# A change to a kernel

A Trainium2 kernel in raw Bass. Each change is traced through the code before it is run; then its result is given, and at the end why.

## The inputs

From the reference program:

~~~python
D_MODEL = 1024
BATCH = 1
SEQ = 256
DEPTH = 2
MIX_WIDTH = D_MODEL
HEAD_DIM = 64
ATTN_WIDTH = D_MODEL // 2
N_Q_HEADS = ATTN_WIDTH // HEAD_DIM
N_KV_HEADS = N_Q_HEADS // 4
KV_WIDTH = N_KV_HEADS * HEAD_DIM
WINDOW = 128
BLOCK = 128
ROPE_THETA = 500000.0
ROPE_DIM = HEAD_DIM // 4
CONV_WIDTH = D_MODEL // 4
CONV_K = 3
POOL_WIDTH = D_MODEL // 4
POOL_WINDOWS = (2, 4, 8, 16)
POOL_GROUP = POOL_WIDTH // len(POOL_WINDOWS)
IN_WIDTH = ATTN_WIDTH + 2 * KV_WIDTH + 3 * CONV_WIDTH + POOL_WIDTH
IN_SPLITS = (ATTN_WIDTH,
             ATTN_WIDTH + KV_WIDTH,
             ATTN_WIDTH + 2 * KV_WIDTH,
             ATTN_WIDTH + 2 * KV_WIDTH + CONV_WIDTH,
             ATTN_WIDTH + 2 * KV_WIDTH + 2 * CONV_WIDTH,
             ATTN_WIDTH + 2 * KV_WIDTH + 3 * CONV_WIDTH)
PEER_HEADS = 8
PEER_NKEYS = 128
PEER_EXPERTS = PEER_NKEYS * PEER_NKEYS
PEER_QDIM = 256
PEER_TOPK = 16
PEER_CHUNK = 128
EPS = 1e-6
MASK_VALUE = -1e30
RMS_EPS = 1e-6
Q_BLOCK = 128
def setup_inputs(seed=0):
    out = dict(first_inputs(seed))
    for name, value in second_inputs(seed + 1).items():
        if name != "x":
            out[name + "_2"] = value
    return out
def setup_inputs(seed=0):
    import zlib
    import numpy as np
    out = dict(_drawn_inputs(seed))
    spreads = {}
    factors = {'norm1_g': 3.192,
     'norm2_g': 20.043,
     'q_norm_g': 8.0,
     'k_norm_g': 8.0,
     'attn_sink': 8.0,
     'mla_q_norm_2': 5.907,
     'mla_kv_norm_2': 2.963,
     'pool_scale': 2.942,
     'rel_bias_2': 3.349,
     'norm_mix_post_2': 6.021,
     'norm_mlp_pre_2': 5.667,
     'norm_mlp_post_2': 6.268,
     'diff_lambda_2': 6.849,
     'diff_subln_2': 8.0}
    for name, (base, spread) in spreads.items():
        noise = np.random.default_rng([zlib.crc32(name.encode()), seed]).standard_normal(out[name].shape)
        drawn = base * np.exp(spread * noise) if base else spread * noise
        out[name] = __import__('jax').numpy.asarray(drawn.astype(out[name].dtype))
    for name, factor in factors.items():
        out[name] = (out[name] * factor).astype(out[name].dtype)
    return out
~~~

## The kernel

This version passes the check below. Parts that the changes do not touch are left out, as marked.

~~~python
from contextlib import ExitStack
import numpy as np
import concourse.bass as bass
from concourse import mybir
F32 = mybir.dt.float32
F32R = mybir.dt.float32r
I32 = mybir.dt.int32
U32 = mybir.dt.uint32
ALU = mybir.AluOpType
ACT = mybir.ActivationFunctionType
X = mybir.AxisListType.X
P = 128
D = 1024
S = 256
T = S // P
KD = D // P
DEPTH = 2
EPS = 1e-6
NEG = -1e30
HD = 64
QW, KVW, CW, PW = 512, 128, 256, 256
QKH = (QW + KVW) // HD
PH, PK = 8, 16
NKEYS = 128
PLACES = 2
HALVES = ((0, 0), (0, 1), (1, 0))
TOKG = 4
STEP = 8
POOLQ = 2
DH, MH, LH = 4, 4, 8
NOPE, ROPE2, VD = 64, 32, 64
LQ = NOPE + ROPE2
QR, KVR = 256, 128
FF = 4096
NB = 3
BW = 512
BUCKETS = 32
GC = D // 512
TWO_PI_HI = 6.28125
TWO_PI_MID = 0.0019340515136718750
TWO_PI_LO = 2 * np.pi - TWO_PI_HI - TWO_PI_MID
ARENA = 39424
N_CONSTS = 7
ROUND_MAGIC = 1.5 * 2 ** 23
class Ring:
    def __init__(self, full, free, uses, per_full=1):
        self.full, self.free, self.per_full = full, free, per_full
        self.at, self.per, self.base = {}, {}, {}
        n, base = len(full), 0
        for block, names in uses.items():
            assert len(names) % n == 0, (block, len(names), n)
            self.base[block], self.per[block] = base, len(names) // n
            base += DEPTH * self.per[block]
            for i, name in enumerate(names):
                self.at[block, name] = (i % n, i // n)
    def buf(self, block, name):
        return self.at[block, name][0]
    def count(self, block, l, name):
        return self.base[block] + l * self.per[block] + self.at[block, name][1] + 1
    def free_at(self, block, l, name):
        return self.free[self.buf(block, name)], self.count(block, l, name)
    def full_at(self, block, l, name, more=0):
        return self.full[self.buf(block, name)], (self.count(block, l, name) + more) * self.per_full
    def emptied_at(self, block, l, name):
        return self.free[self.buf(block, name)], self.count(block, l, name) + 1
    def full_sem(self, block, name):
        return self.full[self.buf(block, name)]
    def free_sem(self, block, name):
        return self.free[self.buf(block, name)]
class Signal:
    def __init__(self, sem, a=0, b=0, step=1, primed=0):
        self.sem, self.step, self.primed = sem, step, primed
        self.per = {"a": a, "b": b}
        self.base = {"a": 0, "b": DEPTH * a}
    def at(self, block, l, k):
        return self.sem, (self.base[block] + l * self.per[block] + k) * self.step + self.primed
    def two_before(self, block, l, k):
        return self.sem, self.base[block] + l * self.per[block] + k
class Region:
    def __init__(self, tensor, start=0):
        self.t, self.at = tensor, start
    def take(self, *shape):
        n = int(np.prod(shape))
        v = self.t[:, self.at:self.at + n]
        self.at += n
        if len(shape) == 2:
            v = v.rearrange("p (a b) -> p a b", a=shape[0])
        elif len(shape) == 3:
            v = v.rearrange("p (a b c) -> p a b c", a=shape[0], b=shape[1])
        elif len(shape) == 4:
            v = v.rearrange("p (a b c d) -> p a b c d", a=shape[0], b=shape[1], c=shape[2])
        return v
def spread(ap, axis, n):
    v = ap.unsqueeze(axis)
    shape = list(v.shape)
    shape[axis] = n
    return v.broadcast_to(shape)
SLABS = {
# ... lines 99 to 104 left out
ACCS = {
# ... lines 106 to 110 left out
         + [f"up{i}" for i in range(8)] + ["dn0", "dn1"],
}
TURNS = {
    "a": [f"h1_{i}" for i in range(4)] + ["keys", "q0", "q1", "k"] + [f"pv{g}" for g in range(4)]
         + ["mix0", "mix1"] + [f"h2_{i}" for i in range(4)] + ["pairs0", "pairs1"],
    "b": [f"h_{i}" for i in range(4)] + [f"pv{g}" for g in range(4)] + ["cq", "ckv", "pv4", "pv5"]
         + [f"qm{i}" for i in range(4)] + [f"km{i}" for i in range(4)] + [f"pv{g}" for g in range(6, 10)]
         + [f"bt{i}" for i in range(6)] + [f"mx_{i}" for i in range(4)] + [f"hm_{i}" for i in range(4)],
}
PROBS = {
    "a": [f"pt{g}_{i}" for g in range(4) for i in range(2)],
    "b": [f"pt{g}_{i}" for g in range(10) for i in range(2)],
}
SLAB_ENDS = {
    "a": {},
    "b": {"misc": "misc1", "uq": "uq1", "ukv": "ukv1", "br0": "br0_1", "br1": "br1_1", "br2": "br2_1", "dn7": "dn1"},
}
def two_blocks(nc, io, out):
    ctx = ExitStack()
    with ctx:
        def sem(name):
            return ctx.enter_context(nc.semaphore(name))
        def sb(name, shape, dt=F32):
            return ctx.enter_context(nc.sbuf_tensor(name, shape, dt))
        acc = ctx.enter_context(nc.psum_tensor("acc", [P, 2, 4, S], F32))
        prob_ps = ctx.enter_context(nc.psum_tensor("prob_ps", [P, 2, 512], F32))
        turn_ps = ctx.enter_context(nc.psum_tensor("turn_ps", [P, 2, 512], F32))
        y_ps = acc[:].rearrange("p b (n x) s -> p b n (x s)", n=2)
        slabs = Ring([sem("slab_full0"), sem("slab_full1")], [None, None], SLABS, per_full=32)
        accs = Ring([sem("acc_full0"), sem("acc_full1")], [sem("acc_free0"), sem("acc_free1")], ACCS)
        turns = Ring([sem("turn_full0"), sem("turn_full1")], [sem("turn_free0"), sem("turn_free1")], TURNS)
# ... lines 142 to 176 left out
        wt_ready = Signal(sem("wt_ready"), a=NKEYS)
        v_used = Signal(sem("v_used"), a=NKEYS)
        u_in = [Signal(sem(f"u_in{q}"), a=NKEYS // PLACES, step=16) for q in range(PLACES)]
        v_in = [Signal(sem(f"v_in{q}"), a=NKEYS // PLACES, step=16) for q in range(PLACES)]
        y_full = Signal(sem("y_full"), a=1)
        layer_done = Signal(sem("layer_done"), a=1, b=1)
        down_used = Signal(sem("down_used"), b=8)
        lam_dot = Signal(sem("lam_dot"), b=1)
        lam_exp = Signal(sem("lam_exp"), b=1)
        relu_done = Signal(sem("relu_done"), b=8)
        u_ready = Signal(sem("u_ready"), b=8)
        t5_in = sem("t5_in")
        t5_row = sem("t5_row")
        t5_kept = sem("t5_kept")
        t5_out = sem("t5_out")
        t5_skew = sem("t5_skew")
        t5_flip = sem("t5_flip")
        t5_done = sem("t5_done")
        stored = sem("stored")
        passed = {e: sem(f"passed_{e}") for e in ("sp", "pe", "dve", "pool")}
# ... lines 197 to 200 left out
        with ExitStack() as first:
            arena, slab, hT = (first.enter_context(nc.sbuf_tensor(n, shape, F32)) for n, shape in
                               (("arena", [P, ARENA]), ("slab", [P, 2, 4096]), ("hT", [P, KD, S])))
        with ExitStack() as second:
            def half(name, shape, dt=F32R):
                return second.enter_context(nc.sbuf_tensor(name, shape, dt))
# ... lines 207 to 243 left out
        G = Region(arena).take(NKEYS, S)
# ... lines 245 to 288 left out
        assert rc.at <= ARENA, rc.at
        rd = Region(arena)
        bn = rd.take(T, D)
        wpre, wpost, wmpre, wmpost = rd.take(D), rd.take(D), rd.take(D), rd.take(D)
        subln = rd.take(P)
        cqg, ckvg = rd.take(QR), rd.take(KVR)
        dlam = rd.take(4, HD)
        bias = rd.take(8, T, S)
        causal = rd.take(T, S)
        qk4 = Region(arena, rd.at)
        dqT, dkT, mqT, mkT = (rd.take(4, S) for _ in range(4))
        qmT, kmT = qk4.take(LH, S), qk4.take(LH, S)
        dv, mv = rd.take(T, 512), rd.take(T, 512)
        cc = rd.take(T, 416)
        g_at = rd.at
        gates = rd.take(T, NB * D)
        uT_at = g_at
        q_at = rd.at
        qn = rd.take(T, LH * LQ)
        kv = rd.take(T, LH * 128)
        kf = rd.take(T, LH * LQ)
        brT = Region(arena, q_at).take(12, S)
        uT = Region(arena, uT_at).take(FF // P, S)
        ob = rd.take(T, NB * BW)
        smb = rd.take(2, 4, S)
        pTb = rd.take(2, 4, 2, P)
        bt = rd.take(T, 512)
        bt2 = rd.take(T, 256)
        cqT, ckvT = rd.take(2, S), rd.take(S)
        assert rd.at <= ARENA, rd.at
        skewed = Region(arena, q_at).take(8, T, S)
        flip = Region(arena, g_at).take(P)
        onehot = Region(arena, g_at + 128).take(512)
        relb = Region(arena, g_at + 640).take(8)
        t5row = Region(arena, g_at + 704).take(512)
        t5_dram = nc.dram_tensor("t5_rows", [8, 512], F32).ap()
        def qpair(t, j):
            return z[:, t, j * P:j * P + P]
        def acc_nat(b, n=512):
            return acc[:, b].rearrange("p (t x) s -> p t (x s)", t=2)[:, :, 0:n]
        def t5_bank(h):
            return acc[:, h % 2, 0:2].rearrange("p x s -> p (x s)")
        def turn_blocks(b):
            return turn_ps[:, b].rearrange("p (k s) -> p k s", k=2)
# ... lines 333 to 354 left out
        def sm_of(block):
            return sm if block == "a" else smb
        def pT_of(block):
            return pT if block == "a" else pTb
        def slab_at(name, block):
            return slab[:, slabs.buf(block, name), :]
        def wait_slab_free(sp, block, l, i):
            names = SLABS[block]
            if i >= 2:
                lay, prev, blk = l, names[i - 2], block
            elif block == "a":
                return
            else:
                return
            if prev.startswith("dn") and prev not in SLAB_ENDS[blk]:
                sp.wait_ge(*down_used.at(blk, lay, int(prev[2:]) + 1))
            else:
                sp.wait_ge(*accs.full_at(blk, lay, SLAB_ENDS[blk].get(prev, prev)))
            sp.sem_inc(passed["sp"], 1)
        def load_halves(sp, block, name, halves):
            for dst, src in halves:
                sp.dma_start(dst, src).then_inc(slabs.full_sem(block, name), 16)
        def columns(block, name, w, n0, n):
            dst = slab_at(name, block).rearrange("p (k n) -> p k n", k=KD)[:, :, 0:n]
            src = w.rearrange("(k p) n -> p k n", p=P)[:, :, n0:n0 + n]
            return [(dst[:, 4 * i:4 * i + 4], src[:, 4 * i:4 * i + 4]) for i in range(2)]
        def rows512(block, name, w):
            dst = slab_at(name, block).rearrange("p (k n) -> p k n", k=4)
            src = w.rearrange("(k p) n -> p k n", p=P)
            return [(dst[:, 2 * i:2 * i + 2], src[:, 2 * i:2 * i + 2]) for i in range(2)]
        def slabs_a(sp, l):
# ... lines 386 to 397 left out
            v = io["peer_v"][l].rearrange("(n p) d -> n p d", p=P)
            sp.wait_ge(*accs.full_at("a", l, "wq2"))
            sp.sem_inc(passed["sp"], 1)
            for q in range(PLACES):
                sp.dma_start(expert_u[:, q], u[q]).then_inc(u_in[q].sem, 16)
                sp.dma_start(expert_v[:, q], v[q]).then_inc(v_in[q].sem, 16)
            def next_u(i, q):
                sp.wait_ge(*ut_full.at("a", l, i - 1))
                sp.sem_inc(passed["sp"], 1)
                sp.dma_start(expert_u[:, q], u[i]).then_inc(u_in[q].sem, 16)
            def next_v(i, q):
                sp.wait_ge(*v_lo.at("a", l, i - 1))
                sp.sem_inc(passed["sp"], 1)
                sp.dma_start(expert_v[:, q], v[i]).then_inc(v_in[q].sem, 16)
            next_u(2, 0)
            with sp.Fori(0, NKEYS // 2 - 2) as it:
                for q in range(2):
                    next_u(it * 2 + (3 + q), (3 + q) % 2)
                    next_v(it * 2 + (2 + q), q)
            next_u(NKEYS - 1, 1)
            next_v(NKEYS - 2, 0)
            next_v(NKEYS - 1, 1)
        def slabs_b(sp, l):
            w = io["w_in_2"][l]
            cols = {"dq": 0, "dk": 512, "dv": 1024, "mq": 1536, "mk": 2048, "mv": 2560, "misc": 3072}
            for i, name in enumerate(SLABS["b"]):
                wait_slab_free(sp, "b", l, i)
                if name in cols:
                    halves = columns("b", name, w, cols[name], 416 if name == "misc" else 512)
                elif name == "uq":
                    dst = slab_at(name, "b")[:, 0:2 * 768].rearrange("p (k n) -> p k n", k=2)
                    src = io["mla_w_uq_2"][l].rearrange("(k p) n -> p k n", p=P)
                    halves = [(dst[:, k], src[:, k]) for k in range(2)]
                elif name == "ukv":
                    dst = slab_at(name, "b")
                    src = io["mla_w_ukv_2"][l]
                    halves = [(dst[:, 512 * k:512 * k + 512], src[:, 512 * k:512 * k + 512]) for k in range(2)]
                elif name.startswith("g"):
                    halves = columns("b", name, w, 3488 + 512 * int(name[1:]), 512)
                elif name.startswith("br"):
                    halves = rows512("b", name, io["w_branch_2"][l][int(name[2:])])
                elif name.startswith("wo"):
                    halves = columns("b", name, io["w_out_2"][l], 512 * int(name[2:]), 512)
                elif name.startswith("up"):
                    halves = columns("b", name, io["w_up_2"][l], 512 * int(name[2:]), 512)
                else:
                    j = int(name[2:])
                    halves = rows512("b", name, io["w_down_2"][l][512 * j:512 * j + 512, :])
                load_halves(sp, "b", name, halves)
        block_ = ctx.enter_context(nc.Block())
        @block_.sync
        def _(sp):
            sp.dma_start(x[:], io["x"][0].rearrange("(t p) d -> p t d", p=P)).then_inc(x_in, 16)
            with sp.Fori(0, DEPTH) as l:
                slabs_a(sp, l)
                sp.wait_ge(*v_used.at("a", l, NKEYS))
                sp.sem_inc(passed["sp"], 1)
            with sp.Fori(0, DEPTH) as l:
                slabs_b(sp, l)
                sp.wait_ge(*accs.full_at("b", l, "dn0"))
                sp.wait_ge(*accs.full_at("b", l, "dn1"))
                sp.sem_inc(passed["sp"], 1)
            sp.wait_ge(*layer_done.at("b", DEPTH - 1, 1))
            sp.dma_start(out[0].rearrange("(t p) d -> p t d", p=P), x[:]).then_inc(stored, 16)
            sp.wait_ge(stored, 16)
        @block_.tensor
        def _(pe):
            def matmul_nat(dst, lhs, w, name, block, k_of, n, ks=KD, t_only=T, start=True, stop=True):
                for t in range(t_only):
                    for k in range(ks):
                        ins = pe.matmul(dst[:, t, 0:n], lhs[:, k, t * P:t * P + P], w(k),
                                        start=start and k == 0, stop=stop and k == ks - 1)
                return ins
            def w8(block, name):
                v = slab_at(name, block).rearrange("p (k n) -> p k n", k=KD)
                return lambda k, a=0, n=512: v[:, k, a:a + n]
            def gemm_nat(block, l, use, name=None, a=0, n=512, lhs=None):
                name = name or use
                w = w8(block, name)
                pe.wait_ge(*slabs.full_at(block, l, name))
                pe.wait_ge(*accs.free_at(block, l, use))
                dst = acc_nat(accs.buf(block, use))
                matmul_nat(dst, hT if lhs is None else lhs, lambda k: w(k, a, n), name, block, None, n)\
                    .then_inc(accs.full_sem(block, use), 1)
            def columns_T(dst, w, lhs, a):
                for k in range(KD):
                    ins = pe.matmul(dst, w(k, a, P), lhs[:, k, :], start=(k == 0), stop=(k == KD - 1))
                return ins
            def gemm_T(block, l, use):
                w = w8(block, use)
                pe.wait_ge(*slabs.full_at(block, l, use))
                pe.wait_ge(*accs.free_at(block, l, use))
                for j in range(4):
                    ins = columns_T(acc[:, accs.buf(block, use), j, :], w, hT, j * P)
                ins.then_inc(accs.full_sem(block, use), 1)
            def turn(block, l, use, blocks, rows=P):
                pe.wait_ge(*turns.free_at(block, l, use))
                b = turns.buf(block, use)
                for i, src in enumerate(blocks):
                    ins = pe.transpose(turn_ps[0:rows, b, i * P:i * P + P], src, ident[:])
                ins.then_inc(turns.full_sem(block, use), 1)
            def turn_rows(block, l, prefix, src, chunks=KD):
                for g in range(chunks // 2):
                    turn(block, l, f"{prefix}{g}",
                         [src[:, t, (2 * g + c) * P:(2 * g + c + 1) * P] for c in range(2) for t in range(T)])
            def wait_turned(block, l, *uses):
                for u in uses:
                    pe.wait_ge(*turns.emptied_at(block, l, u))
            def score(block, l, g):
                d = group(block, g)
                use = f"sc{g}"
                pe.wait_ge(*accs.free_at(block, l, use))
                b = accs.buf(block, use)
                for hh in range(2):
                    for t in range(T):
                        ins = pe.matmul(acc[:, b, 2 * hh + t, :], d["q"](hh, t), d["k"](hh), start=True, stop=True)
                ins.then_inc(accs.full_sem(block, use), 1)
            def turn_probs(block, l, g):
                p = sm_of(block)[:, g % 2]
                pe.wait_ge(*p_ready.at(block, l, g + 1))
                for i in range(2):
                    use = f"pt{g}_{i}"
                    pe.wait_ge(*probs.free_at(block, l, use))
                    for u in range(2):
                        for kt in range(2):
                            ins = pe.transpose(prob_ps[:, probs.buf(block, use), (2 * u + kt) * P:(2 * u + kt + 1) * P],
                                               p[:, 2 * i + u, kt * P:kt * P + P], ident[:])
                    ins.then_inc(probs.full_sem(block, use), 1)
# ... lines 526 to 624 left out
                def route(c):
                    pe.wait_ge(*accs.emptied_at("a", l, f"wq{c}"))
                    pe.wait_ge(*accs.free_at("a", l, f"s{c}"))
                    b = accs.buf("a", f"s{c}")
                    for t in range(T):
                        for j in range(4):
                            ins = pe.matmul(acc[:, b, 2 * t + j // 2, (j % 2) * P:(j % 2) * P + P],
                                            pqT[:, c % 2, j, t * P:t * P + P], keysT[:, j % 2, :],
                                            start=True, stop=True)
                    ins.then_inc(accs.full_sem("a", f"s{c}"), 1)
# ... lines 635 to 654 left out
                def turn_u(i, m):
                    u = expert_u[:, m % 2]
                    pe.wait_ge(*u_in[m % 2].at("a", l, i // 2 + 1 if isinstance(i, int) else loop_var[0] * 2 + (3 + m // 2)))
                    if not (isinstance(i, int) and i == 0):
                        pe.wait_ge(*ut_act.at("a", l, i))
                        pe.wait_ge(*ut_dve.at("a", l, i))
                    for k in range(KD):
                        ins = pe.transpose(turn_ps[:, k // 4, (k % 4) * P:(k % 4 + 1) * P], u[:, k * P:k * P + P], ident[:])
                    ins.then_inc(ut_full.sem, 1)
                loop_var = [None]
                def activations(i, m):
                    pe.wait_ge(*ut_act.at("a", l, i + 1))
                    pe.wait_ge(*ut_dve.at("a", l, i + 1))
                    if not (isinstance(i, int) and i < 2):
                        pe.wait_ge(*gelu_done.at("a", l, i - 1))
                    for k in range(KD):
                        for n, (uh, hh) in enumerate(HALVES):
                            ins = pe.matmul(prob_ps[:, m % 2, 0:S], utr[:, m % 2, uh, k * P:k * P + P], hTr[:, hh, k, :],
                                            start=(k == 0 and n == 0), stop=(k == KD - 1 and n == 2))
                    ins.then_inc(am_full.sem, 1)
# ... lines 675 to 720 left out
            with pe.Fori(0, DEPTH) as l:
# ... lines 722 to 775 left out
                for i in range(2):
# ... lines 777 to 779 left out
                    for t in range(T):
                        ins = pe.matmul(dst[:, t, :], ckvT[:, t * P:t * P + P], wkv[:, 512 * i:512 * i + 512],
                                        start=True, stop=True)
                    ins.then_inc(accs.full_sem("b", use), 1)
                gemm_nat("b", l, "g2")
                pe.wait_ge(*qk_ready.at("b", l, 3))
# ... lines 786 to 813 left out
                for c in range(NB):
                    wait_turned("b", l, f"bt{2 * c}", f"bt{2 * c + 1}")
                    pe.wait_ge(*slabs.full_at("b", l, f"br{c}"))
                    w = slab_at(f"br{c}", "b").rearrange("p (k n) -> p k n", k=4)
                    for n in range(GC):
                        use = f"br{c}_{n}"
                        pe.wait_ge(*accs.free_at("b", l, use))
                        dst = acc_nat(accs.buf("b", use))
                        for t in range(T):
                            for k in range(4):
                                ins = pe.matmul(dst[:, t, :], brT[:, 4 * c + k, t * P:t * P + P],
                                                w[:, k, 512 * n:512 * n + 512], start=(k == 0), stop=(k == 3))
                        ins.then_inc(accs.full_sem("b", use), 1)
                pe.wait_ge(*mix_ready.at("b", l, 4))
                turn_rows("b", l, "mx_", bn)
                wait_turned("b", l, "mx_2", "mx_3")
                gemm_nat("b", l, "wo0")
                gemm_nat("b", l, "wo1")
                pe.wait_ge(*h_ready.at("b", l, 2))
                turn_rows("b", l, "hm_", bn)
                wait_turned("b", l, "hm_2", "hm_3")
                for i in range(8):
                    gemm_T("b", l, f"up{i}")
                pe.wait_ge(*accs.free_at("b", l, "dn0"))
                pe.wait_ge(*accs.free_at("b", l, "dn1"))
                for j in range(8):
                    pe.wait_ge(*slabs.full_at("b", l, f"dn{j}"))
                    pe.wait_ge(*u_ready.at("b", l, j + 1))
                    w = slab_at(f"dn{j}", "b").rearrange("p (k n) -> p k n", k=4)
                    for n in range(GC):
                        dst = acc_nat(accs.buf("b", f"dn{n}"))
                        for t in range(T):
                            for k in range(4):
                                ins = pe.matmul(dst[:, t, :], uT[:, 4 * j + k, t * P:t * P + P],
                                                w[:, k, 512 * n:512 * n + 512],
                                                start=(j == 0 and k == 0), stop=(j == 7 and k == 3))
                        if j == 7:
                            ins.then_inc(accs.full_sem("b", f"dn{n}"), 1)
                    if j < 7:
                        ins.then_inc(down_used.sem, 1)
                pe.drain().then_inc(down_used.sem, 1)
        def keep_turned(eng, block, l, use, dst, rows=P, n=512):
            eng.wait_ge(*turns.full_at(block, l, use))
            src = turn_ps[0:rows, turns.buf(block, use), 0:n]
            if len(dst.shape) == 3:
                src = src.rearrange("p (k s) -> p k s", k=dst.shape[1])
            copy(eng, dst, src).then_inc(turns.free_sem(block, use), 1)
        def copy(eng, dst, src):
            return eng.copy(dst, src) if eng is nc.scalar else eng.tensor_copy(dst, src)
        def keep_probs(eng, block, l, g, i):
            use = f"pt{g}_{i}"
            eng.wait_ge(*probs.full_at(block, l, use))
            dst = pT_of(block)[:, g % 2, 2 * i:2 * i + 2].rearrange("p u k s -> p (u k s)")
            copy(eng, dst, prob_ps[:, probs.buf(block, use), :]).then_inc(probs.free_sem(block, use), 1)
        @block_.scalar
        def _(act):
            act = nc.scalar
            def load(sem, dst, src):
                act.dma_start(dst, src).then_inc(sem, 16)
            def wide(row, n):
                return row.unsqueeze(0).broadcast_to([P, n])
            def keep_acc(block, l, use, *pairs):
                act.wait_ge(*accs.full_at(block, l, use))
                for dst, src in pairs[:-1]:
                    act.copy(dst, src)
                act.copy(*pairs[-1]).then_inc(accs.free_sem(block, use), 1)
            def nat(block, use, n=512):
                return acc_nat(accs.buf(block, use), n)
            def whole(block, use):
                return acc[:, accs.buf(block, use)]
            def exps(block, l, g):
                act.wait_ge(*sm_ready.at(block, l, g + 1))
                s = sm_of(block)
                if block == "a":
                    act.activation(esink[:, g % 2], esink[:, g % 2], ACT.Exp)
                for u in range(4):
                    ins = act.activation(s[:, g % 2, u], s[:, g % 2, u], ACT.Exp, bias=nm[:, g % 2, u:u + 1],
                                         accum_out=den[:, g % 2, u:u + 1])
                ins.then_inc(p_ready.sem, 1)
# ... lines 893 to 952 left out
                def wq_kept(c):
                    keep_acc("a", l, f"wq{c}", (pqT[:, c % 2], whole("a", f"wq{c}")))
                def s_kept(c):
                    src = whole("a", f"s{c}").rearrange("p (t x) s -> p t (x s)", t=2)
                    keep_acc("a", l, f"s{c}", (scores[:, :, 4 * c:4 * c + 4].rearrange("p t b k -> p t (b k)"), src))
# ... lines 958 to 972 left out
                def u_high(i, m):
                    act.wait_ge(*ut_full.at("a", l, i + 1))
                    act.copy(utr[:, m % 2, 0], turn_ps[:].rearrange("p b s -> p (b s)")).then_inc(ut_act.sem, 1)
                def gelu(i, m):
                    act.wait_ge(*am_full.at("a", l, i + 1))
                    if not (isinstance(i, int) and i < 2):
                        act.wait_ge(*wt_ready.at("a", l, i - 1))
                    act.activation(ga[:, m % 2, :], prob_ps[:, m % 2, 0:S], ACT.Gelu).then_inc(gelu_done.sem, 1)
                def v_high(i, m, place):
                    act.wait_ge(*v_in[m % 2].at("a", l, place + 1))
                    if not (isinstance(i, int) and i == 0):
                        act.wait_ge(*v_used.at("a", l, i))
                    act.copy(vr[:, 0], expert_v[:, m % 2]).then_inc(v_hi.sem, 1)
# ... lines 986 to 1012 left out
            with act.Fori(0, DEPTH) as l:
# ... lines 1014 to 1026 left out
                def gate_kept(i):
                    use = f"g{i}"
                    act.wait_ge(*accs.full_at("b", l, use))
                    act.activation(gates[:, :, 512 * i:512 * i + 512], nat("b", use), ACT.Tanh, scale=0.5)\
                        .then_inc(accs.free_sem("b", use), 1)
                keep_acc("b", l, "dq", (dqT, whole("b", "dq")))
                keep_acc("b", l, "dk", (dkT, whole("b", "dk")))
# ... lines 1034 to 1038 left out
                keep_probs(act, "b", l, 1, 0)
                act.wait_ge(*turns.full_at("b", l, "pv0"))
                exps("b", l, 2)
                keep_acc("b", l, "mk", (mkT, whole("b", "mk")))
# ... lines 1043 to 1072 left out
                keep_probs(act, "b", l, 8, 0)
                exps("b", l, 9)
                keep_probs(act, "b", l, 9, 0)
                for c in range(NB):
                    keep_turned(act, "b", l, f"bt{2 * c}", brT[:, 4 * c:4 * c + 2])
                for g in (0, 2):
                    keep_turned(act, "b", l, f"mx_{g}", hT[:, 2 * g:2 * g + 2, :])
                for n in range(GC):
                    keep_acc("b", l, f"wo{n}", (bn[:, :, 512 * n:512 * n + 512], nat("b", f"wo{n}")))
                for g in (0, 2):
                    keep_turned(act, "b", l, f"hm_{g}", hT[:, 2 * g:2 * g + 2, :])
                for i in range(8):
                    use = f"up{i}"
                    act.wait_ge(*accs.full_at("b", l, use))
                    if i >= 2:
                        act.wait_ge(*u_ready.at("b", l, i - 1))
                    act.activation(smb[:, i % 2], whole("b", use), ACT.Relu).then_inc(accs.free_sem("b", use), 1)
                for n in range(GC):
                    keep_acc("b", l, f"dn{n}", (bn[:, :, 512 * n:512 * n + 512], nat("b", f"dn{n}")))
                act.wait_ge(*layer_done.at("b", l, 1))
        @block_.gpsimd
        def _(pool):
            def inverse_roots(block, l, k, n):
                nc.gpsimd.wait_ge(*var_ready.at(block, l, k))
                nc.gpsimd.tensor_tensor(rstd[:, 0:n], var[:, 0:n], neghalf[:, 0:n], ALU.pow).then_inc(rstd_ready.sem, 1)
            nc.gpsimd.wait_ge(consts_in, 16 * N_CONSTS)
            with nc.gpsimd.Fori(0, DEPTH) as l:
                for k, n in enumerate((T, T * QKH, T)):
                    inverse_roots("a", l, k + 1, n)
                nc.gpsimd.wait_ge(*turns.emptied_at("a", l, "pairs0"))
                nc.gpsimd.sem_inc(passed["pool"], 1)
                with nc.gpsimd.Fori(0, S // TOKG // STEP) as it:
                    nc.gpsimd.tensor_copy(second_keys, pairsT[:, 1, bass.ds(it * (STEP * TOKG), STEP * TOKG)])
                    nc.gpsimd.drain()
                    for j in range(STEP):
                        n = it * STEP + j
                        nc.gpsimd.wait_ge(*gates_full.two_before("a", l, n + 1))
                        nc.gpsimd.sem_inc(passed["pool"], 1)
                        for q in range(POOLQ):
                            tok = j * TOKG + q
                            ins = nc.gpsimd.tensor_scalar(rows[:, j % 2, 1, q, :], iota[:], second_keys[:, tok:tok + 1],
                                                          None, ALU.is_equal)
                        ins.then_inc(plain_rows.sem, 1)
                    nc.gpsimd.drain()
            with nc.gpsimd.Fori(0, DEPTH) as l:
                for k, n in enumerate((T, 2 * T, T * DH, T, T, T)):
                    inverse_roots("b", l, k + 1, n)
        @block_.vector
        def _(dve_):
            dve = nc.vector
            def mean_squares(rows, scratch, n, at=0):
                for t in range(T):
                    ins = dve.tensor_tensor_reduce(scratch[:, t], rows[:, t], rows[:, t], 1.0 / n, EPS, ALU.mult,
                                                   ALU.add, var[:, at + t:at + t + 1])
                return ins
            def square_means(sq, rows, heads, n, at=0):
                dve.tensor_tensor(sq, rows, rows, ALU.mult)
                dve.drain()
                dve.tensor_reduce(var[:, at:at + heads].rearrange("p (t h) -> p t h", t=T),
                                  sq.rearrange("p t (h e) -> p t h e", e=n), X, ALU.add)
                dve.drain()
                return dve.tensor_scalar(var[:, at:at + heads], var[:, at:at + heads], 1.0 / n, EPS, ALU.mult, ALU.add)
            def scaled(block, l, k, dst, rows, gain):
                dve.wait_ge(*rstd_ready.at(block, l, k))
                for t in range(T):
                    ins = dve.scalar_tensor_tensor(dst[:, t], rows[:, t], rstd[:, t:t + 1], gain, ALU.mult, ALU.mult)
                return ins
            def modulated(block, l, k, gain, shift):
                mean_squares(x, hn, D).then_inc(var_ready.sem, 1)
                scaled(block, l, k, hn, x, gain)
                dve.drain()
                dve.tensor_tensor(hn[:, :, :], hn[:, :, :], spread(shift, 1, T), ALU.add).then_inc(h_ready.sem, 1)
            def rotate(heads1, heads2, cos, sin, tmp):
                n = heads1.shape[2]
                c, s = spread(cos, 2, n), spread(sin, 2, n)
                dve.tensor_tensor(tmp[0], heads1, c, ALU.mult)
                dve.tensor_tensor(tmp[1], heads2, s, ALU.mult)
                dve.tensor_tensor(tmp[2], heads2, c, ALU.mult)
                dve.tensor_tensor(tmp[3], heads1, s, ALU.mult)
                dve.drain()
                dve.tensor_tensor(heads1, tmp[0], tmp[1], ALU.subtract)
                return dve.tensor_tensor(heads2, tmp[2], tmp[3], ALU.add)
# ... lines 1155 to 1176 left out
            def sums(block, l, g):
                dve.wait_ge(*p_ready.at(block, l, g + 1))
                if block == "a":
                    dve.tensor_tensor(den[:, g % 2], den[:, g % 2], esink[:, g % 2], ALU.add)
                    dve.drain()
                dve.reciprocal(rden[:, g % 2], den[:, g % 2])
                keep_probs(dve, block, l, g, 1)
# ... lines 1184 to 1391 left out
                def u_low(i, m):
                    dve.wait_ge(*ut_act.at("a", l, i + 1))
                    dve.tensor_tensor(utr[:, m % 2, 1], turn_ps[:].rearrange("p b s -> p (b s)"),
                                      utr[:, m % 2, 0].bitcast(F32), ALU.subtract).then_inc(ut_dve.sem, 1)
                def weighted(i, m):
                    dve.wait_ge(*gelu_done.at("a", l, i + 1))
                    row = G[:, i, :] if isinstance(i, int) else G[:, bass.ds(i, 1), :].rearrange("p a s -> p (a s)")
                    g = ga[:, m % 2, :]
                    dve.tensor_tensor(g, g, row, ALU.mult)
                    dve.drain()
                    dve.tensor_copy(wtr[:, m % 2, 0], g)
                    dve.drain()
                    dve.tensor_tensor(wtr[:, m % 2, 1], g, wtr[:, m % 2, 0].bitcast(F32), ALU.subtract)\
                        .then_inc(wt_ready.sem, 1)
                def v_low(i, m):
                    dve.wait_ge(*v_hi.at("a", l, i + 1))
                    dve.tensor_tensor(vr[:, 1], expert_v[:, m % 2], vr[:, 0].bitcast(F32), ALU.subtract)\
                        .then_inc(v_lo.sem, 1)
# ... lines 1410 to 1436 left out
            with dve.Fori(0, DEPTH) as l:
# ... lines 1438 to 1519 left out
                for c in range(NB):
                    for n in range(GC):
                        use, cols = f"br{c}_{n}", slice(512 * n, 512 * n + 512)
                        dve.wait_ge(*accs.full_at("b", l, use))
                        if c == 0 and n == 0:
                            dve.wait_ge(*accs.emptied_at("b", l, "g5"))
                        gcol = gates[:, :, c * D + 512 * n:c * D + 512 * n + 512]
                        for t in range(T):
                            ins = dve.scalar_tensor_tensor(bt[:, t], gcol[:, t], 1.0, acc_nat(accs.buf("b", use))[:, t],
                                                           ALU.add, ALU.mult)
                        ins.then_inc(accs.free_sem("b", use), 1)
                        dve.drain()
                        for t in range(T):
# ... lines 1533 to 1539 left out
                def add_normed(k, gain):
                    btf = bt.rearrange("p t e -> p (t e)")
                    for t in range(T):
                        dve.tensor_tensor_reduce(btf, bn[:, t], bn[:, t], 1.0 / D, EPS, ALU.mult, ALU.add, var[:, t:t + 1])
                        dve.drain()
                    dve.drain().then_inc(var_ready.sem, 1)
                    dve.wait_ge(*rstd_ready.at("b", l, k))
                    for t in range(T):
                        dve.scalar_tensor_tensor(bn[:, t], bn[:, t], rstd[:, t:t + 1], gain, ALU.mult, ALU.mult)
                    dve.drain()
                    return dve.tensor_tensor(x[:], x[:], bn[:, :, :], ALU.add)
                for g in (1, 3):
                    keep_turned(dve, "b", l, f"mx_{g}", hT[:, 2 * g:2 * g + 2, :])
                dve.wait_ge(*accs.emptied_at("b", l, "wo0"))
                dve.wait_ge(*accs.emptied_at("b", l, "wo1"))
                add_normed(4, wpost)
                dve.drain()
                mean_squares(x, bn, D).then_inc(var_ready.sem, 1)
                scaled("b", l, 5, bn, x, wmpre).then_inc(h_ready.sem, 1)
                for g in (1, 3):
                    keep_turned(dve, "b", l, f"hm_{g}", hT[:, 2 * g:2 * g + 2, :])
                for i in range(8):
                    dve.wait_ge(*accs.emptied_at("b", l, f"up{i}"))
                    dve.tensor_tensor(uT[:, 4 * i:4 * i + 4], smb[:, i % 2], smb[:, i % 2], ALU.mult).then_inc(u_ready.sem, 1)
                dve.wait_ge(*accs.emptied_at("b", l, "dn0"))
                dve.wait_ge(*accs.emptied_at("b", l, "dn1"))
                add_normed(6, wmpost).then_inc(layer_done.sem, 1)
                dve.drain()
def constants():
    tok = np.arange(S)
    rel = tok[:, None] - tok[None, :]
    def tiles(m):
        return np.ascontiguousarray(m.reshape(T, P, S).transpose(1, 0, 2)).astype(np.float32)
# ... lines 1573 to 1598 left out
def kernel(**inputs):
# ... lines 1600 to 1602 left out
    arrays, io = {}, {}
    for name, a in {**inputs, **constants()}.items():
        a = np.ascontiguousarray(a)
        arrays[f"in_{name}"] = a
        io[name] = nc.dram_tensor(f"in_{name}", a.shape, mybir.dt.from_np(a.dtype), kind="ExternalInput").ap()
    out = nc.dram_tensor("out_x", (1, S, D), F32, kind="ExternalOutput").ap()
# ... lines 1609 to 1612 left out
~~~

## The check

Each version is built for the chip and then run in the instruction-level simulator with its race detector on. The run must end, and the outputs must be finite and agree with the reference within bounds. A version can fail by a data race, a semaphore race, a deadlock, NaN or inf, wrong values, a read of memory that it has not written, or a refusal by the build. The simulator fills memory that was never written with NaN and refuses most reads of bytes that still belong to an earlier tile. The race detector takes semaphore waits and drains, with what follows from them, as order. Queue order serves between TensorE's matmuls and transposes, except in the row-tile case below; on another engine it does not order a compute instruction's write after an earlier compute instruction's read, whatever the distance. It also counts as data races, when nothing orders them, two engines on one PSUM bank and 32-partition quadrant, reads included; two matmuls from different row tiles of one tiling mode into one bank and quadrant; and two Pool instructions in which different Q7 cores both read or both write the same 16 partitions, the cores being counted from each operand's start partition. A wait on an engine's compute instruction covers its earlier compute instructions. Most reads of SBUF or PSUM bytes last written under another tensor's name are refused, padding included.

## Change 1, to the kernel above

~~~diff
--- before.py
+++ after.py
@@ -117,6 +117,7 @@
          + [f"qm{i}" for i in range(4)] + [f"km{i}" for i in range(4)] + [f"pv{g}" for g in range(6, 10)]
          + [f"bt{i}" for i in range(6)] + [f"mx_{i}" for i in range(4)] + [f"hm_{i}" for i in range(4)],
 }
+MLP = SLABS["b"][-16:]
 PROBS = {
     "a": [f"pt{g}_{i}" for g in range(4) for i in range(2)],
     "b": [f"pt{g}_{i}" for g in range(10) for i in range(2)],
@@ -183,7 +184,10 @@
         down_used = Signal(sem("down_used"), b=8)
         lam_dot = Signal(sem("lam_dot"), b=1)
         lam_exp = Signal(sem("lam_exp"), b=1)
-        relu_done = Signal(sem("relu_done"), b=8)
+        hm_hi = Signal(sem("hm_hi"), b=4)
+        mlp_hi = Signal(sem("mlp_hi"), b=32)
+        mlp_lo = Signal(sem("mlp_lo"), b=32)
+        mlp_half = Signal(sem("mlp_half"), b=15)
         u_ready = Signal(sem("u_ready"), b=8)
         t5_in = sem("t5_in")
         t5_row = sem("t5_row")
@@ -295,7 +299,8 @@
         dlam = rd.take(4, HD)
         bias = rd.take(8, T, S)
         causal = rd.take(T, S)
-        qk4 = Region(arena, rd.at)
+        qk_at = rd.at
+        qk4 = Region(arena, qk_at)
         dqT, dkT, mqT, mkT = (rd.take(4, S) for _ in range(4))
         qmT, kmT = qk4.take(LH, S), qk4.take(LH, S)
         dv, mv = rd.take(T, 512), rd.take(T, 512)
@@ -308,14 +313,30 @@
         kv = rd.take(T, LH * 128)
         kf = rd.take(T, LH * LQ)
         brT = Region(arena, q_at).take(12, S)
-        uT = Region(arena, uT_at).take(FF // P, S)
         ob = rd.take(T, NB * BW)
         smb = rd.take(2, 4, S)
         pTb = rd.take(2, 4, 2, P)
+        relu_b = Region(arena, rd.at - 2048).take(2, 4, S)
+        hi_at = rd.at
         bt = rd.take(T, 512)
         bt2 = rd.take(T, 256)
         cqT, ckvT = rd.take(2, S), rd.take(S)
         assert rd.at <= ARENA, rd.at
+        with ExitStack() as third:
+            def place(name, *shape, dt=F32R):
+                return third.enter_context(nc.sbuf_tensor(name, [P, *shape], dt))
+            place("beside_weights", qk_at, dt=F32)
+            w_hi01 = place("w_hi01", 2, 2048)
+            hm_hi_r = place("hm_hi_r", KD, S)
+            place("beside_tokens", uT_at - qk_at - 6144, dt=F32)
+            uTr = place("uTr", 2, FF // P, S)
+            place("beside_relu", hi_at - uT_at - 2 * (FF // P) * S, dt=F32)
+            w_hi2 = place("w_hi2", 2048)
+            place("beside_high", ARENA - hi_at - 2048, dt=F32)
+            slab_lo = place("slab_lo", 2, 4096)
+            hm_lo_r = place("hm_lo_r", KD, S)
+        w_hi = [w_hi01[:, 0], w_hi01[:, 1], w_hi2[:]]
+        hm_r = [hm_hi_r, hm_lo_r]
         skewed = Region(arena, q_at).take(8, T, S)
         flip = Region(arena, g_at).take(P)
         onehot = Region(arena, g_at + 128).take(512)
@@ -417,11 +438,31 @@
             next_u(NKEYS - 1, 1)
             next_v(NKEYS - 2, 0)
             next_v(NKEYS - 1, 1)
+        def mlp_raw(name, where=slab):
+            ks = KD if name.startswith("up") else 4
+            v = where[:, slabs.buf("b", name), :].rearrange("p (k n) -> p k n", k=ks)
+            n = v.shape[2] // 2
+            return lambda h: v[:, :, n * h:n * h + n]
+        def mlp_source(name, l):
+            if name.startswith("up"):
+                src, a, n = io["w_up_2"][l], 512 * int(name[2:]), 256
+            else:
+                src, a, n = io["w_down_2"][l][512 * int(name[2:]):512 * int(name[2:]) + 512, :], 0, 512
+            src = src.rearrange("(k p) n -> p k n", p=P)
+            return lambda h: src[:, :, a + n * h:a + n * h + n]
+        def mlp_high(u):
+            return w_hi[u % 3].rearrange("p (k n) -> p k n", k=KD if u < 16 else 4)
+        def mlp_operand(u, part):
+            return mlp_high(u) if part == 0 else mlp_raw(MLP[u // 2], slab_lo)(u % 2)
         def slabs_b(sp, l):
             w = io["w_in_2"][l]
             cols = {"dq": 0, "dk": 512, "dv": 1024, "mq": 1536, "mk": 2048, "mv": 2560, "misc": 3072}
             for i, name in enumerate(SLABS["b"]):
-                wait_slab_free(sp, "b", l, i)
+                if name in MLP[2:]:
+                    sp.wait_ge(*mlp_half.at("b", l, MLP.index(name) - 1))
+                    sp.sem_inc(passed["sp"], 1)
+                else:
+                    wait_slab_free(sp, "b", l, i)
                 if name in cols:
                     halves = columns("b", name, w, cols[name], 416 if name == "misc" else 512)
                 elif name == "uq":
@@ -438,12 +479,15 @@
                     halves = rows512("b", name, io["w_branch_2"][l][int(name[2:])])
                 elif name.startswith("wo"):
                     halves = columns("b", name, io["w_out_2"][l], 512 * int(name[2:]), 512)
-                elif name.startswith("up"):
-                    halves = columns("b", name, io["w_up_2"][l], 512 * int(name[2:]), 512)
+                if name[:2] in ("up", "dn"):
+                    s = MLP.index(name)
+                    dst, src = mlp_raw(name), mlp_source(name, l)
+                    sp.dma_start(dst(0), src(0)).then_inc(slabs.full_sem("b", name), 16)
+                    if s >= 2:
+                        wait_slab_free(sp, "b", l, i)
+                    sp.dma_start(dst(1), src(1)).then_inc(slabs.full_sem("b", name), 16)
                 else:
-                    j = int(name[2:])
-                    halves = rows512("b", name, io["w_down_2"][l][512 * j:512 * j + 512, :])
-                load_halves(sp, "b", name, halves)
+                    load_halves(sp, "b", name, halves)
         block_ = ctx.enter_context(nc.Block())
         @block_.sync
         def _(sp):
@@ -833,24 +877,38 @@
                 turn_rows("b", l, "hm_", bn)
                 wait_turned("b", l, "hm_2", "hm_3")
                 for i in range(8):
-                    gemm_T("b", l, f"up{i}")
+                    use = f"up{i}"
+                    pe.wait_ge(*accs.free_at("b", l, use))
+                    for h in range(2):
+                        u = 2 * i + h
+                        pe.wait_ge(*mlp_lo.at("b", l, u + 1))
+                        for j in range(2):
+                            for k in range(KD):
+                                for n, (wp, hp) in enumerate(HALVES):
+                                    ins = pe.matmul(acc[:, accs.buf("b", use), 2 * h + j, :],
+                                                    mlp_operand(u, wp)[:, k, j * P:j * P + P], hm_r[hp][:, k, :],
+                                                    start=(k == 0 and n == 0), stop=(k == KD - 1 and n == 2))
+                        ins.then_inc(*((accs.full_sem("b", use), 1) if h else (mlp_half.sem, 1)))
                 pe.wait_ge(*accs.free_at("b", l, "dn0"))
                 pe.wait_ge(*accs.free_at("b", l, "dn1"))
                 for j in range(8):
-                    pe.wait_ge(*slabs.full_at("b", l, f"dn{j}"))
                     pe.wait_ge(*u_ready.at("b", l, j + 1))
-                    w = slab_at(f"dn{j}", "b").rearrange("p (k n) -> p k n", k=4)
                     for n in range(GC):
+                        u = 16 + 2 * j + n
+                        pe.wait_ge(*mlp_lo.at("b", l, u + 1))
                         dst = acc_nat(accs.buf("b", f"dn{n}"))
                         for t in range(T):
                             for k in range(4):
-                                ins = pe.matmul(dst[:, t, :], uT[:, 4 * j + k, t * P:t * P + P],
-                                                w[:, k, 512 * n:512 * n + 512],
-                                                start=(j == 0 and k == 0), stop=(j == 7 and k == 3))
+                                for m, (wp, up) in enumerate(HALVES):
+                                    ins = pe.matmul(dst[:, t, :], uTr[:, up, 4 * j + k, t * P:t * P + P],
+                                                    mlp_operand(u, wp)[:, k, :], start=(j == 0 and k == 0 and m == 0),
+                                                    stop=(j == 7 and k == 3 and m == 2))
                         if j == 7:
                             ins.then_inc(accs.full_sem("b", f"dn{n}"), 1)
-                    if j < 7:
-                        ins.then_inc(down_used.sem, 1)
+                        elif n == 0:
+                            ins.then_inc(mlp_half.sem, 1)
+                        else:
+                            ins.then_inc(down_used.sem, 1)
                 pe.drain().then_inc(down_used.sem, 1)
         def keep_turned(eng, block, l, use, dst, rows=P, n=512):
             eng.wait_ge(*turns.full_at(block, l, use))
@@ -1079,14 +1137,32 @@
                     keep_turned(act, "b", l, f"mx_{g}", hT[:, 2 * g:2 * g + 2, :])
                 for n in range(GC):
                     keep_acc("b", l, f"wo{n}", (bn[:, :, 512 * n:512 * n + 512], nat("b", f"wo{n}")))
-                for g in (0, 2):
-                    keep_turned(act, "b", l, f"hm_{g}", hT[:, 2 * g:2 * g + 2, :])
-                for i in range(8):
-                    use = f"up{i}"
-                    act.wait_ge(*accs.full_at("b", l, use))
-                    if i >= 2:
-                        act.wait_ge(*u_ready.at("b", l, i - 1))
-                    act.activation(smb[:, i % 2], whole("b", use), ACT.Relu).then_inc(accs.free_sem("b", use), 1)
+                def slab_high(i):
+                    act.wait_ge(*slabs.full_at("b", l, MLP[i]))
+                    for u in (2 * i, 2 * i + 1):
+                        if u >= 3:
+                            before = MLP[(u - 3) // 2]
+                            if (u - 3) % 2 == 0:
+                                act.wait_ge(*mlp_half.at("b", l, (u - 3) // 2 + 1))
+                            elif before.startswith("up"):
+                                act.wait_ge(*accs.full_at("b", l, before))
+                            else:
+                                act.wait_ge(*down_used.at("b", l, int(before[2:]) + 1))
+                        act.copy(mlp_high(u), mlp_raw(MLP[i])(u % 2)).then_inc(mlp_hi.sem, 1)
+                slab_high(0)
+                for g in range(4):
+                    act.wait_ge(*turns.full_at("b", l, f"hm_{g}"))
+                    act.copy(hm_r[0][:, 2 * g:2 * g + 2].rearrange("p k s -> p (k s)"),
+                             turn_ps[:, turns.buf("b", f"hm_{g}"), :]).then_inc(hm_hi.sem, 1)
+                for i in range(16):
+                    if i < 15:
+                        slab_high(i + 1)
+                    if i < 8:
+                        use = f"up{i}"
+                        act.wait_ge(*accs.full_at("b", l, use))
+                        if i >= 2:
+                            act.wait_ge(*u_ready.at("b", l, i - 1))
+                        act.activation(relu_b[:, i % 2], whole("b", use), ACT.Relu).then_inc(accs.free_sem("b", use), 1)
                 for n in range(GC):
                     keep_acc("b", l, f"dn{n}", (bn[:, :, 512 * n:512 * n + 512], nat("b", f"dn{n}")))
                 act.wait_ge(*layer_done.at("b", l, 1))
@@ -1556,11 +1632,29 @@
                 dve.drain()
                 mean_squares(x, bn, D).then_inc(var_ready.sem, 1)
                 scaled("b", l, 5, bn, x, wmpre).then_inc(h_ready.sem, 1)
-                for g in (1, 3):
-                    keep_turned(dve, "b", l, f"hm_{g}", hT[:, 2 * g:2 * g + 2, :])
-                for i in range(8):
-                    dve.wait_ge(*accs.emptied_at("b", l, f"up{i}"))
-                    dve.tensor_tensor(uT[:, 4 * i:4 * i + 4], smb[:, i % 2], smb[:, i % 2], ALU.mult).then_inc(u_ready.sem, 1)
+                def slab_low(i):
+                    for u in (2 * i, 2 * i + 1):
+                        dve.wait_ge(*mlp_hi.at("b", l, u + 1))
+                        dve.tensor_tensor(mlp_operand(u, 1), mlp_raw(MLP[i])(u % 2), mlp_high(u).bitcast(F32),
+                                          ALU.subtract).then_inc(mlp_lo.sem, 1)
+                slab_low(0)
+                for g in range(4):
+                    dve.wait_ge(*hm_hi.at("b", l, g + 1))
+                    hi, lo = (r[:, 2 * g:2 * g + 2].rearrange("p k s -> p (k s)") for r in hm_r)
+                    dve.tensor_tensor(lo, turn_ps[:, turns.buf("b", f"hm_{g}"), :], hi.bitcast(F32), ALU.subtract)\
+                        .then_inc(turns.free_sem("b", f"hm_{g}"), 1)
+                for i in range(16):
+                    if i < 15:
+                        slab_low(i + 1)
+                    if i < 8:
+                        r = relu_b[:, i % 2]
+                        uh, ul = (uTr[:, part, 4 * i:4 * i + 4] for part in range(2))
+                        dve.wait_ge(*accs.emptied_at("b", l, f"up{i}"))
+                        dve.tensor_tensor(r, r, r, ALU.mult)
+                        dve.drain()
+                        dve.tensor_copy(uh, r)
+                        dve.drain()
+                        dve.tensor_tensor(ul, r, uh.bitcast(F32), ALU.subtract).then_inc(u_ready.sem, 1)
                 dve.wait_ge(*accs.emptied_at("b", l, "dn0"))
                 dve.wait_ge(*accs.emptied_at("b", l, "dn1"))
                 add_normed(6, wmpost).then_inc(layer_done.sem, 1)
~~~

### Trace

1. Hunks in order.
- `MLP`: the last 16 slab names. By the uses in `slabs_b` and the PE loops, index s = 0..7 is up0..up7 and s = 8..15 is dn0..dn7. The `SLABS` lines are left out.
- Signals: `relu_done` is replaced by `hm_hi` (4), `mlp_hi` (32), `mlp_lo` (32), `mlp_half` (15).
- `qk_at` names an arena offset.
- `uT` is dropped. `relu_b` sits on `pTb`. Stack `third` overlays float32r tensors on `arena`, `slab` and `hT`.
- Helpers `mlp_raw`, `mlp_source`, `mlp_high`, `mlp_operand`. SP gets a new first wait on `mlp_half`.
- SP loads MLP slabs as column halves, with `wait_slab_free` between the two.
- PE: up and down matmuls in three passes, waiting on `mlp_lo`.
- ACT: `slab_high`, copies into `hm_hi_r`, Relu into `relu_b`.
- DVE: `slab_low`, `hm_lo_r`, square and split into `uTr`.

2. Overlay offsets, in fp32 words, with `third` starting where `first` started (the lines between are partly left out).
- `qk_at` = 2048+4096+128+256+128+256+4096+512 = 11520.
- `w_hi01` (4096) covers dqT..mkT, and `hm_hi_r` (2048) covers dv and mv. `beside_tokens` = 6976−6144 = 832 = `cc`.
- `uT_at` = 18496. `uTr` = 16384 = gates 6144 + qn 1536 + kv 2048 + kf 1536 + ob 3072 + smb 2048.
- `beside_relu` = 2048 = `pTb` = `relu_b`. `hi_at` = 36928.
- `w_hi2` covers bt, bt2 and cqT. `beside_high` = 39424−36928−2048 = 448.
- `slab_lo` therefore lies exactly on `slab`, and `hm_lo_r` on `hT`. The overlay has the same extent as `first`, so no space is added.

3. Do the counts match the constants?
- `mlp_half`: 8 increments at h = 0, plus 7 at `n == 0` for j < 7, gives 15.
- `down_used`: 7 plus the drain gives 8.
- `mlp_hi` and `mlp_lo`: 16 slabs × 2 = 32. `hm_hi`: 4.
- Highest waits: SP needs `mlp_half` 14 at s = 15. ACT needs `mlp_half` 15 at u = 31 and `down_used` 6 at u = 30. All are reachable.
- Each slab still receives 2×16 = 32. Half 0 of slab s is issued after `mlp_half` s−1, which follows ACT's `slabs.full_at` wait for slab s−2. Two slabs never fill one count together.

4. Is there a cycle?
- Trip i = 0: `slab_high(1)` at u = 3 needs `mlp_half` 1. PE needs `mlp_lo` 1 and hm_2, hm_3 emptied. DVE does both before its loop.
- Trip i = 4: `slab_high(5)` needs up3 full and `mlp_half` 5. PE up4 needs Relu 2, issued earlier, and `mlp_lo` 9 from `slab_low(4)`.
- Trip i = 8: u = 19 needs `mlp_half` 9. PE needs dn0 and dn1 free (Relu 6 and 7, both earlier on ACT), `u_ready` 1 and `mlp_lo` 17.
- Trip i = 14: u = 31 needs dn6 n = 0, which needs `mlp_lo` 29 from `slab_low(14)`.
Every wait points backwards.

5. Ring `w_hi[u % 3]`. Unit u overwrites unit u−3.
- For even u−3, ACT waits on `mlp_half` (u−3)//2+1, the increment on that half's last matmul. For odd u−3 it waits on `accs.full_at` or `down_used`.
- DVE's read of `mlp_high(u-3)` is covered because PE waited on `mlp_lo` first.
- u = 0 and 1 overwrite the q/k area after ACT's wait on wo1 full, which covers earlier PE reads.
- u = 2 overwrites `bt` after the `hm_*` waits, which follow `h_ready` and hence `add_normed(4, wpost)`.
- `add_normed(6, ...)` rewrites `bt` after dn0 and dn1 are emptied. Ordered at both ends.

6. PSUM.
- `turn_ps`: ACT reads buffer g, and DVE reads it only after `hm_hi` g+1. PE refills it after DVE's `turns.free_sem` increment. The DVE subtract has one PSUM input.
- Up: `acc[:, b, 2h+j, :]` puts two 256-column groups in one bank. The Trainium skill, "PSUM — Partial Sum Buffer", states that a starting matmul clears the bank's written-bits and leaves the data. Group j = 0 ends its 24 matmuls before j = 1 starts, so nothing is lost.
- Down: each `dst[:, t, :]` is a full bank, started once at j = k = m = 0.

7. Names and first writers.
- `hm_hi_r` is written by ACT and `hm_lo_r` by DVE, all four g, before `wait_turned("b", l, "hm_2", "hm_3")` passes.
- `uTr` chunk i is written before `u_ready` i+1.
- Relu i rewrites `relu_b[:, i % 2]` after `u_ready` i−1, the last read of trip i−2.
- `slab_lo` unit u is written after `mlp_hi` u+1, so after ACT's read of the same bytes.
- Values: up half h holds columns 256h.., output row 2h+j takes columns 128(2h+j), as before. Down half n holds columns 512n.

8. Early refill of half 0: does half 0 of slab s touch only half 0 of slab s−2? `mlp_raw` uses `ks = KD if name.startswith("up") else 4`.
- Up view: 8 rows of 512. Half 0 is k·512+[0,256), half 1 is k·512+[256,512).
- Dn view: 4 rows of 1024. Half 0 is k·1024+[0,512).
- s = 2..7 (up after up) and s = 10..15 (dn after dn): same view, halves coincide.
- s = 8, dn0 after up6 in the same buffer: half 0 writes [0,512), [1024,1536), [2048,2560), [3072,3584). That includes [256,512), [1280,1536), [2304,2560), [3328,3584), which are rows k = 0, 2, 4, 6 of up6 half 1, unit u = 13.

9. What orders that DMA? SP waits on `mlp_half.at("b", l, 7)`, then issues `sp.dma_start(dst(0), src(0))`. `wait_slab_free` comes only after it.
- Increment 7 sits on the last matmul of up6, h = 0 (u = 12). Behind it lie `mlp_lo` 13, `mlp_hi` 13 (both u = 12) and Relu 4, which follows `slab_high(5)` (u = 10, 11). None of these reaches u = 13.
- Three accesses of u = 13 are unordered with the DMA write: ACT's `act.copy(mlp_high(13), mlp_raw(...)(1))` reading `slab`, DVE's subtract reading `slab` and writing `slab_lo`, and PE's matmuls with `wp = 1` reading `slab_lo`, which come after the increment in PE's queue.
- The first two involve the same tensor name as the DMA, so the conflict does not depend on the overlay.
- s = 9 repeats it: dn1 half 0 after `mlp_half` 8 overlaps up7 half 1, u = 15.

10. Remaining places. Layer 1 must rewrite the overlaid arena parts, `hT` and `slab` under their own names before reading them. Those writers are partly left out and come later than step 9 in any case. The semaphore total grows by 3 and cannot be formed from the printed lines.

11. Weighing. Steps 2 to 7 close, so the run should reach the MLP of block b, layer 0. The missing order in step 9 exists on every schedule. ACT's copy of u = 13 needs only up6 loaded and `mlp_half` 6, so it most likely precedes the dn0 DMA, and the write then meets an unordered earlier read. If the DMA landed first, ACT's read of the same bytes would instead meet an unordered earlier write, which is a data race too. Wrong values rank second. The expected first failure is a data race on the slab buffer at the change from up to dn layout.

Verdict before the run: it fails with a data race (chance of passing: 4 in 100).

### Result

The version failed with a data race.

~~~text
RaceCondition: Single-core race (core 0)
WRITE(slab) without proper synchronization with prior op READ(slab_lo) which is PE instruction #14170, but this WRITE is only synchronized with PE instructions through #14167. The current op is SDMA packets on HWDGE queue of SP (qSPDynamicHW) engines 0,1,2,3,4,5,6,7,8,9,10,11,12,13,14,15 (#657 on engine 0).
Prior Instruction I-4134 :  PE Matmult out=[dt.float32@acc_set+512:[[2048, 128], [1, 256]]] in=[dt.float32r@hm_hi_r_set:[[2048, 128], [1, 256]], dt.float32r@slab_lo_set+256:[[8192, 128], [1, 128]]] start_tensor_calc=False stop_tensor_calc=False tile_size=(128, 128) tile_position=(0, 0) 
Current Instruction I-858 :  SP DMACopy out=[dt.float32@slab_set:[[8192, 128], [1024, 4], [1, 512]], R64[SP_bcreg0_lo:SP_bcreg0_hi]] in=[dt.float32@in_w_down_2_set:R[SP_tmp_730][[1024, 128], [131072, 4], [1, 512]], R64[SP_bcreg0_lo:SP_bcreg0_hi]] queue=qSPDynamicHW mode=Copy oob_is_err=True cce_op=AluOpType.bypass single_packet=False ant_dge_precooked=True  update:S[slab_full0]+=16
~~~

## Trying a fix

Step 9 found it: I-858 is dn0's half-0 DMA, pattern [1024, 4], [1, 512]; I-4134 reads `slab_lo`+256, up6 half 1, as PE #14170, past #14167 from `mlp_half` 7. dn0 and dn1 need up6 and up7 full first; the other slabs keep their split.

~~~diff
--- before.py
+++ after.py
@@ -459,5 +459,5 @@
             cols = {"dq": 0, "dk": 512, "dv": 1024, "mq": 1536, "mk": 2048, "mv": 2560, "misc": 3072}
             for i, name in enumerate(SLABS["b"]):
-                if name in MLP[2:]:
+                if name in MLP[2:] and name not in ("dn0", "dn1"):
                     sp.wait_ge(*mlp_half.at("b", l, MLP.index(name) - 1))
                     sp.sem_inc(passed["sp"], 1)
~~~

`wait_slab_free` now precedes half 0 of dn0 and dn1, and `accs.full_at` for up6 or up7 follows both halves' matmuls and, through `mlp_lo`, the ACT and DVE reads. Half 1 already waited there, so no cycle is added; the repeated wait and its `passed` increment keep the counts. The main risk is a later fault that this race hid, in the down pass or in layer 1's rewrite of overlaid bytes by left-out lines. Chance of passing: 85 in 100.

The patched version passed the check.

The run confirms that the wait before half 0 of dn0 and dn1 removes the race and that nothing it hid fails the check; the patched version was not run on a chip. The patch cures the fault. It gives up loading those two halves while PE is on half 1 of up6 or up7. The other place is `mlp_raw`: contiguous halves in both layouts would keep that overlap. The second `wait_slab_free` for dn0 and dn1 is now redundant.

## Why change 1 failed

The deciding rule comes from the check and its message: a DMA write must be synchronised with every earlier read of its bytes by a compute engine, whatever tensor name the read used. Before the change SP issued neither half of an MLP slab until `wait_slab_free` had covered the whole old slab, so the row length did not matter.

A chip would be exposed too (not run): the Trainium skill, "Trainium Architecture — The Big Picture", says engines synchronise only through semaphores, so `w_down_2` words could replace low parts that PE still reads.

The trace in hindsight. Steps 8 and 9 decided it: step 8 found the overlap, step 9 the missing wait. The message names the third access of step 9, PE reading `slab_lo`, and shows it as the prior operation. It confirms step 2's placement of `slab_lo` on `slab`, which rested on left-out lines. Step 1's slab order rested on the left-out `SLABS`; the alternation of the two `acc` buffers in steps 4 and 9 follows from the printed last line of `ACCS` and `i % n` in `Ring`. The patched version settles step 10's doubts for the simulator, and it orders step 9's second overlap, dn1 over up7, as well.

To carry over. When a buffer is refilled half by half on a signal that frees only one half, list the words each half covers in the old occupant's view and in the new one's, above all where the row length changes between them.
